# Two-layer recurrent and attention mixer model with dense and expert feed-forward

A Trainium2 kernel in Tile, and a series of changes to it. Each change is traced through the code, then its result is given.

The kernel carries 256 tokens of width 1024 through two layers of mixers, output projection, cross-attention and feed-forward, held as token-major `xt` and as feature-major hi and lo parts `xh` and `xl`. `chunk` loads a weight piece by DMA into a `raw` ring, splits it into `whi` and `wlo`, and `mm3` sums three products of the parts in one PSUM tile. In `moe`, router logits give each token two experts, matmuls with `strict` and `ones` count each token's position within its expert, and `order` sorts the experts by load, expert 0 ahead of all, so that busy ones stand at even places. `gather` builds one-hot slot matrices from `self.slots` and `self.pos` and collects the tokens of up to two experts at a time. Tile derives waits from tile accesses, and a tile takes a slot of its tag once the earlier holder's accessors are done.

## The inputs

The reference program's inputs, by name, type and shape:

~~~text
x: float32 [1, 256, 1024]
mem: float32 [1, 256, 1024]
mem_ln_g: float32 [1024]
mem_ln_b: float32 [1024]
w_in_0: float32 [1024, 7952]
b_in_0: float32 [7952]
m_conv_0: float32 [4, 512]
m_norm_0: float32 [512]
m_up_0: float32 [512, 1024]
f_up_0: float32 [512, 1024]
r_mu_0: float32 [1792]
r_wbias_0: float32 [512]
r_wB_0: float32 [64, 512]
r_abias_0: float32 [512]
r_aB_0: float32 [64, 512]
r_gB_0: float32 [128, 512]
r_kk_0: float32 [512]
r_ka_0: float32 [512]
r_rk_0: float32 [512]
r_ln_g_0: float32 [512]
r_ln_b_0: float32 [512]
r_up_0: float32 [512, 1024]
w_out_0: float32 [1024, 1024]
ln1_g_0: float32 [1024]
ln1_b_0: float32 [1024]
x_wq_0: float32 [1024, 1024]
x_wkv_0: float32 [1024, 2048]
x_wo_0: float32 [1024, 1024]
ln2_g_0: float32 [1024]
ln2_b_0: float32 [1024]
ff_wgu_0: float32 [1024, 5632]
ff_wd_0: float32 [2816, 1024]
ln3_g_0: float32 [1024]
ln3_b_0: float32 [1024]
w_in_1: float32 [1024, 7984]
b_in_1: float32 [7984]
m_conv_1: float32 [4, 512]
m_norm_1: float32 [512]
m_up_1: float32 [512, 1024]
f_up_1: float32 [512, 1024]
r_mu_1: float32 [1824]
r_wbias_1: float32 [512]
r_wB_1: float32 [64, 512]
r_abias_1: float32 [512]
r_aB_1: float32 [64, 512]
r_vbias_1: float32 [512]
r_vB_1: float32 [32, 512]
r_gB_1: float32 [128, 512]
r_kk_1: float32 [512]
r_ka_1: float32 [512]
r_rk_1: float32 [512]
r_ln_g_1: float32 [512]
r_ln_b_1: float32 [512]
r_up_1: float32 [512, 1024]
w_out_1: float32 [1024, 1024]
ln1_g_1: float32 [1024]
ln1_b_1: float32 [1024]
x_wq_1: float32 [1024, 1024]
x_wkv_1: float32 [1024, 2048]
x_wo_1: float32 [1024, 1024]
ln2_g_1: float32 [1024]
ln2_b_1: float32 [1024]
ex_router_1: float32 [1024, 8]
ex_router_b_1: float32 [8]
ex_wgu_1: float32 [8, 1024, 7168]
ex_wd_1: float32 [8, 3584, 1024]
ln3_g_1: float32 [1024]
ln3_b_1: float32 [1024]
~~~

## The kernel

This version passes the check below. Parts that the changes do not touch are left out, as marked.

~~~python
import math
from contextlib import ExitStack
import numpy as np
import concourse.bass as bass
import concourse.tile as tile
from concourse import mybir
F32 = mybir.dt.float32
F32R = mybir.dt.float32r
BF = mybir.dt.bfloat16
U8 = mybir.dt.uint8
U32 = mybir.dt.uint32
AF = mybir.ActivationFunctionType
OP = mybir.AluOpType
AX = mybir.AxisListType
PSUM = bass.MemoryType.PSUM
P = 128
D = 1024
S = 256
KD = D // P
RW = 512
DFF = 2816
KF = DFF // P
NE = 8
DFE = 3584
KE = DFE // P
GE = DFE // 512
ALPHA = (2.0 * 2) ** 0.25
LN_EPS = 1e-5
HN_EPS = 1e-6
GN_EPS = 64e-5
DECAY = math.exp(-0.5)
NEG = -30000.0
# ... lines 33 to 43 left out
def small_tile(get, like):
    z = [np.zeros(like + (n,), np.float32) for n in (32, 28, 28, 24)]
    v = get('r_vres') if get('r_vres') is not None else z[0]
    return np.concatenate([v, get('m_i'), z[1], get('m_f'), z[2], get('f_f'), z[3]], axis=-1)
AHEAD = 2000
ASIDE = 3
FIRST = 65536.0
RAWS = 6
XGS = 5
ORDER = 'm p0 q0 p1 q1 c0 f p2 q2 p3 q3 x g0 g1 c1 h2 g2'.split()
def fm_order():
    out = ['A', 'B', 'C']
    for o in ORDER:
        if o[0] == 'p':
            out += [f'r_{t}{o[1]}' for t in 'rkv']
        elif o == 'm':
            out += [f'm_qk{j}' for j in range(4)]
        elif o == 'f':
            out += [f'f_{t}{j}' for t in 'qk' for j in range(4)]
    return out
FM_TILES = fm_order()
MIXED = ['A', 'B', 'C'] + [f'r_{t}{j}' for j in range(4) for t in 'rkv']
def fm_tile(name, get, like):
    if name == 'A':
        return np.concatenate([get('r_w'), get('r_a')], axis=-1)
    if name == 'B':
        return get('r_g')
    if name == 'C':
        return small_tile(get, like)
    j = int(name[-1])
    return get(name[:-1])[..., j * P:(j + 1) * P]
def chunked(w, n):
    k, c = w.shape
    return np.ascontiguousarray(w.reshape(k // P, P, c // n, n).transpose(2, 1, 0, 3)).reshape(c // n, P, -1)
def row_chunked(w, r):
    k, c = w.shape
    return np.ascontiguousarray(w.reshape(k // (r * P), r, P, c).transpose(0, 2, 1, 3)).reshape(k // (r * P), P, -1)
VEC_SPEC = {}
# ... lines 82 to 97 left out
def pack(inputs):
    I = {k: np.asarray(v) for k, v in inputs.items()}
    A = {}
# ... lines 101 to 104 left out
    def put(name, vec):
        o, w = spec[name]
        pv[:, o:o + w] = vec.reshape(w, P).T
    for l in range(2):
# ... lines 109 to 111 left out
        def gw(n):
            return W[:, lay[n][0]:lay[n][1]] if n in lay else None
        def gb(n):
            return b[lay[n][0]:lay[n][1]] if n in lay else None
        def gm(n):
            if n not in lay:
                return None
            if n[0] != 'r':
                return np.zeros((lay[n][1] - lay[n][0],), np.float32)
            return mu[lay[n][0] - r0:lay[n][1] - r0]
# ... lines 122 to 160 left out
CST = {}
# ... lines 162 to 179 left out
class Model:
    def __init__(self, ctx, tc, A, out, dbg=None):
        self.ctx, self.tc, self.nc, self.A, self.out, self.dbg = ctx, tc, tc.nc, A, out, dbg or {}
    def dump(self, name, ap):
        if name in self.dbg:
            if ap.dtype == F32R:
                ap = ap.bitcast(F32)
            self.nc.gpsimd.dma_start(self.dbg[name], ap)
    def setup(self, ip):
        nc, tc, ctx, A = self.nc, self.tc, self.ctx, self.A
        self.cp = ctx.enter_context(tc.tile_pool(name="const", bufs=1))
        self.xp = ctx.enter_context(tc.tile_pool(name="resid", bufs=1))
        self.stat = ctx.enter_context(tc.tile_pool(name="stat", bufs=4))
        constants()
        ncst, nall = CST['incl'][0], CST['negts'][0] + P
        self.ident = self.cp.tile([P, P], F32, name="ident")
        self.cst = self.cp.tile([P, ncst - P], F32, name="cst")
        npv = column_table()['size'][0]
        self.pv = self.cp.tile([P, npv], F32, name="pv")
# ... lines 199 to 201 left out
        self.pvh = self.cp.tile([P, npv], F32, name="pvh")
        nc.vector.tensor_scalar(self.pvh, self.pv, 0.5, None, op0=OP.mult)
        self.pvc = self.cp.tile([P, 8], F32, name="pvc")
# ... lines 205 to 208 left out
        self.pvo = self.cp.tile([P, npv], F32, name="pvo")
        self.mub = self.cp.tile([P, 2 * n], F32, name="mub")
# ... lines 211 to 214 left out
        self.identb = self.cp.tile([P, P], BF, name="identb")
        nc.vector.tensor_copy(self.identb, self.ident)
        self.negst = self.cp.tile([P, P], BF, name="negst")
        self.negts = self.cp.tile([P, P], BF, name="negts")
        self.keep = self.cp.tile([P, 4, P], U8, name="keep")
        t = ip.tile([P, 3, P], F32, name="cst2")
# ... lines 221 to 225 left out
        self.mhalf = self.cp.tile([P, 16], F32, name="mhalf")
        nc.vector.memset(self.mhalf, -0.5)
        zero = self.cp.tile([P, 1], F32, name="zero")
        nc.vector.memset(zero, 0.0)
        self.zeros = zero.to_broadcast([P, S])
    def c(self, name):
        o, w = CST[name]
        return self.cst[:, o - P:o - P + w]
    def v(self, name, j=0, t=None):
        o, w = VEC_SPEC[name]
        return (self.pv if t is None else t)[:, o + j:o + j + 1]
    def chunk(self, src, kt, n):
        nc, e = self.nc, kt * n
        pool, nraw = self._turn(0)
        raw = pool.tile([P, 1024], F32, name="raw", tag="raw", bufs=nraw)
        pool, nparts = self._turn(1)
        hi = pool.tile([P, 1024], F32R, name="whi", tag="whi", bufs=nparts)
        lo = pool.tile([P, 1024], F32R, name="wlo", tag="wlo", bufs=nparts)
        nc.sync.dma_start(raw[:, :e], src)
        nc.scalar.copy(hi[:, :e], raw[:, :e])
        eng = nc.gpsimd if self.aside and self.aside.pop(0) else nc.vector
        eng.tensor_tensor(lo[:, :e], raw[:, :e], hi[:, :e].bitcast(F32), op=OP.subtract)
        f = lambda t: t[:, :e].rearrange("p (k n) -> p k n", k=kt)
        return f(hi), f(lo)
    def stream(self, ctx, raw, parts, side="left"):
        pool = ctx.enter_context(self.tc.tile_pool(name=f"stream_{side}", bufs=1, side=side, reuse_waits="tile"))
        self.ring(ctx, [pool, raw], [pool, parts])
    def ring(self, ctx, *slots):
        self.rings.append(slots)
        self.used.update({id(r): [self.count] * r[1] for r in slots})
        ctx.callback(lambda: self.rings.remove(slots))
    def _turn(self, i):
        r = min((r[i] for r in self.rings if len(r) > i), key=lambda r: self.used[id(r)][0])
        self.count += 1
        self.used[id(r)] = self.used[id(r)][1:] + [self.count]
        return r
    def psum(self, ctx, side="left", **banks):
        for n in 'grapyto':
            setattr(self, n + 'p', ctx.enter_context(self.tc.tile_pool(
                name="ps_" + n, bufs=banks[n], space=PSUM, side=side, reuse_waits="tile")) if n in banks else None)
    def mm3(self, ps, wh, wl, xh, xl, kt, w_stat, wsl, xsl, first=True, last=True):
        nc = self.nc
        n = 0
        for k in range(kt):
            for a, b in ((wh, xh), (wh, xl), (wl, xh)):
                w, x = a[:, k, wsl], b[:, k, xsl]
                l, r = (w, x) if w_stat else (x, w)
                nc.tensor.matmul(ps, l, r, start=first and n == 0, stop=last and n == 3 * kt - 1)
                n += 1
    def split(self, hi, lo, src):
        self.nc.scalar.copy(hi, src)
        self.nc.vector.tensor_tensor(lo, src, hi.bitcast(F32), op=OP.subtract)
    def to_fm(self, pp, xt, xh, xl, tt, h):
        nc = self.nc
        ps = pp.tile([P, 4, P], F32, name="tp", tag="t")
        for k in range(4):
            nc.tensor.transpose(ps[:, k], xt[:, (4 * h + k) * P:(4 * h + k + 1) * P], self.ident)
        o = (slice(None), slice(4 * h, 4 * h + 4), slice(tt * P, (tt + 1) * P))
        self.split(xh[o], xl[o], ps)
    def load_ln(self, name):
        t = self.rs.tile([P, 2, D], F32, name="lngb")
        self.nc.sync.dma_start(t, self.A[name].to_broadcast([P, 2, D]))
        return t[:, 0], t[:, 1]
    def moments(self, r, half=None):
        nc = self.nc
        st = self.stat.tile([P, 12], F32, name="lnst")
        for h in range(2):
            if half:
                half(h)
            nc.vector.bn_stats(st[:, 6 * h:6 * h + 6], r[:, h * 512:(h + 1) * 512])
        mv = self.stat.tile([P, 2], F32, name="lnmv")
        nc.vector.bn_aggr(mv, st)
        ve = self.stat.tile([P, 2], F32, name="lnve")
        nc.vector.tensor_scalar(ve[:, 0:1], mv[:, 1:2], LN_EPS, None, op0=OP.add)
        nc.gpsimd.tensor_tensor(ve[:, 1:2], ve[:, 0:1], self.mhalf[:, 0:1], op=OP.pow)
        return mv[:, 0:1], ve[:, 1:2]
    def layer_norm(self, r, out, gb, half=None, then=None):
        nc = self.nc
        mean, rstd = self.moments(r, half)
        for h in range(2):
            s = slice(h * 512, (h + 1) * 512)
            nc.vector.scalar_tensor_tensor(out[:, s], r[:, s], mean, gb[0][:, s], op0=OP.subtract, op1=OP.mult)
            nc.vector.scalar_tensor_tensor(out[:, s], out[:, s], rstd, gb[1][:, s], op0=OP.mult, op1=OP.add)
            if then:
                then(h)
    def residual(self, tt, ps, gb, xh, xl):
        nc, xt = self.nc, self.xt
        r = self.rs.tile([P, D], F32, name="lnr", bufs=2)
        def add(h):
            s = slice(h * 512, (h + 1) * 512)
            nc.vector.scalar_tensor_tensor(r[:, s], xt[:, tt, s], ALPHA, ps[h], op0=OP.mult, op1=OP.add)
        self.layer_norm(r, xt[:, tt], gb, add, lambda h: self.to_fm(self.tp, xt[:, tt], xh, xl, tt, h))
    def out_proj(self, W, xs, tail, lname, xh, xl, done=None, mid=None):
        n = W.shape[0]
        ps = [[self.op.tile([P, 512], F32, name="ops", tag="o") for h in range(2)] for tt in range(2)]
        def part(k, w, tt, h):
            self.mm3(ps[tt][h], *w, *xs(k), 1, False, slice(h * 512, (h + 1) * 512), slice(tt * P, (tt + 1) * P),
                     first=k == 0, last=k == n - 1)
        for k in range(n - tail):
            w = self.chunk(W[k], 1, D)
            for tt in range(2):
                for h in range(2):
                    part(k, w, tt, h)
        ws = [self.chunk(W[k], 1, D) for k in range(n - tail, n)]
        if mid:
            mid()
        gb = self.load_ln(lname)
        self.aside = [False] * (7 - tail) + [True] * ASIDE
        for tt in range(2):
            for h in range(2):
                for i, w in enumerate(ws):
                    part(n - tail + i, w, tt, h)
            self.residual(tt, ps[tt], gb, xh, xl)
            if done:
                done(tt)
    def attention(self, l, xh, xl, v_first, lc):
        tc, nc, A = self.tc, self.nc, self.A
        with ExitStack() as ctx:
            hp = ctx.enter_context(tc.tile_pool(name="mx_h", bufs=1, reuse_waits="tile"))
            self.acc = hp.tile([P, KD, S], F32, name="acc")
            with ExitStack() as c2:
                self.psum(c2, g=2, r=2, a=2, p=1, y=1)
                self.tp = self.ap
                self.wk = wk = c2.enter_context(tc.tile_pool(name="mx_w", bufs=1, reuse_waits="tile"))
                self._mixer_heads(l, xh, xl, v_first)
            self.dump(f'merged{l}', self.acc)
            self.rs = lc.enter_context(tc.tile_pool(name="xres", bufs=1, side="right", reuse_waits="tile"))
            self.stream(lc, 4, 4, side="right")
            with ExitStack() as c2:
                self.psum(c2, g=2, t=2, o=4)
                wk = c2.enter_context(tc.tile_pool(name="x_w", bufs=1, reuse_waits="tile"))
                self.xt = self.rs.tile([P, 2, D], F32, name="xt")
                mh = wk.tile([P, KD, S], F32R, name="mgh", tag="oh")
                ml = wk.tile([P, KD, S], F32R, name="mgl", tag="ol")
                for q in range(4):
                    o = (slice(None), slice(2 * q, 2 * q + 2))
                    nc.scalar.activation(mh[o], self.acc[o], AF.Copy, scale=0.5)
                    nc.vector.scalar_tensor_tensor(ml[o], self.acc[o], 0.5, mh[o].bitcast(F32), op0=OP.mult,
                                                   op1=OP.subtract)
                memp = (ctx if l else lc).enter_context(tc.tile_pool(name="mem", bufs=1, side="right", reuse_waits="tile"))
                self.mem = [memp.tile([P, KD, S], F32R, name=f"mem{i}") for i in range(2)]
                vt = wk.tile([P, 2, D], F32, name="vt")
                kT = wk.tile([P, KD, S], F32, name="kT")
                def memory():
                    for tt in range(2):
                        nc.sync.dma_start(self.xt[:, tt], (self.xd if l else A['x'])[:, tt])
                    nc.sync.dma_start(kT, self.memT)
                    for q in range(4):
                        o = (slice(None), slice(2 * q, 2 * q + 2))
                        self.split(*[m[o] for m in self.mem], kT[o])
                self.out_proj(A[f'w_out_{l}'], lambda k: (mh[:, k:k + 1], ml[:, k:k + 1]), 4, f'ln1_{l}', xh, xl,
                              mid=memory)
                self.dump(f'x1_{l}', self.xt)
                if self.dbg.get('stop') != 3 * l + 1:
                    self.cross(l, wk, xh, xl, vt, kT)
    def _heads_out(self):
        return [self.wk.tile([P, 4, S], F32R, name=n, tag=n, bufs=2) for n in ("hTh", "hTl")]
    def _mix(self, l, ps, out, name, i):
        nc = self.nc
        mu = self.v(f'mu.{name}.{l}')
        nc.scalar.activation(out[:, i], ps, AF.Identity, bias=self.v(f'b.{name}.{l}'), scale=self.v(f'mu.{name}.{l}', 0, self.pvo))
        nc.vector.scalar_tensor_tensor(out[:, i, 1:], ps[:, :S - 1], mu, out[:, i, 1:], op0=OP.mult, op1=OP.add)
    def _mix_first(self, l, out, name):
        o = (MIXED.index(name) + len(MIXED) * l)
        self.nc.vector.tensor_tensor(out[:, :, 0], out[:, :, 0], self.mub[:, o:o + 3], op=OP.subtract)
    def _mixer_heads(self, l, xh, xl, v_first):
        nc, wk, gp = self.nc, self.wk, self.gp
        A = self.A
        full = slice(0, S)
        def fm(*names):
            for i, t in enumerate(names):
                if i % 2 == 0:
                    ps = gp.tile([P, 2, S], F32, name="fps", tag="g")
                w = self.chunk(A[f'w_fm_{l}'][FM_TILES.index(t)], KD, P)
                self.mm3(ps[:, i % 2], *w, xh, xl, KD, True, slice(0, P), full)
                yield i, t, ps[:, i % 2]
        def tm(n):
            ps = [gp.tile([P, RW], F32, name="fps", tag="g") for _ in range(2)]
# ... lines 404 to 410 left out
        self.wa = wk.tile([P, RW], F32, name="wa")
        nc.scalar.dma_start(self.wa, A[f'r_wa_{l}'])
        self.gB = wk.tile([P, RW], F32, name="gB")
        nc.scalar.dma_start(self.gB, A[f'r_gB_{l}'])
        def bias_tm(i):
            t = wk.tile([P, RW], F32, name="b_tm", bufs=1)
            nc.scalar.dma_start(t, A[f'b_tm_{l}'][:, i * RW:(i + 1) * RW].to_broadcast([P, RW]))
            return t
        self.grams = []
        for i in range(8):
            g = wk.tile([P, 512], F32, name=f"gram{i}")
            nc.gpsimd.memset(g, 0.0)
            self.grams.append(g)
        mm = wk.tile([P, 3, S], F32, name="mm")
# ... lines 425 to 437 left out
        def pair(j):
            x = wk.tile([P, 3, S], F32, name="rx", tag="rx", bufs=4)
            for i, t, ps in fm(*[f'r_{t}{j}' for t in 'rkv']):
                self._mix(l, ps, x, t, i)
            self._mix_first(l, x, f'r_r{j}')
            mixed[j] = x
        hm = {}
        def mlstm():
            qk = wk.tile([P, 4, S], F32, name="mqk", tag="w4", bufs=4)
            for j, _, ps in fm(*[f'm_qk{j}' for j in range(4)]):
                u = wk.tile([P, S + 3], F32, name="cu", tag="cu", bufs=2)
                nc.gpsimd.memset(u[:, 0:3], 0.0)
                nc.scalar.activation(u[:, 3:], ps, AF.Identity, bias=self.v(f'b.m_qk{j}.{l}'))
                y = wk.tile([P, S], F32, name="cy", tag="c1", bufs=3)
# ... lines 452 to 455 left out
                th = wk.tile([P, S], F32, name="cth", tag="c1", bufs=3)
                nc.scalar.activation(th, y, AF.Tanh, scale=0.5)
                nc.vector.scalar_tensor_tensor(qk[:, j], th, 1.0, y, op0=OP.add, op1=OP.mult)
            v1 = wk.tile([P, 2, 4, P + 1], F32, name="mv1", tag="w4", bufs=4)
# ... lines 460 to 465 left out
            mo = wk.tile([P, 2, RW], F32, name="mo", tag="w4", bufs=4)
# ... lines 467 to 476 left out
        def fox():
            fq = wk.tile([P, 4, S], F32, name="fq", tag="w4", bufs=4)
            fk = wk.tile([P, 4, S], F32, name="fk", tag="w4", bufs=4)
            fv = wk.tile([P, 2, RW], F32, name="fv", tag="w4", bufs=4)
# ... lines 481 to 525 left out
    def _gate_rows(self, l, pc):
        nc, wk = self.nc, self.wk
        lo = slice(64, 128)
        t = wk.tile([P, 3, S], F32, name="lsg", tag="rx", bufs=4)
# ... lines 530 to 533 left out
        q = wk.tile([P, S], F32, name="grow")
# ... lines 535 to 541 left out
        ps = self.tp.tile([P, 2, P], F32, name="tp", tag="a")
        for tt in range(2):
            nc.tensor.transpose(ps[:, tt], q[:, tt * P:(tt + 1) * P], self.ident)
        self.qc = wk.tile([P, 2, P], F32, name="gcol")
        nc.scalar.copy(self.qc, ps)
        em = wk.tile([P, 2, 4], F32, name="gem")
        nc.vector.tensor_tensor(em, self.qc[:, :, 32:36], self.qc[:, :, 64:68], op=OP.add)
        self.em = wk.tile([P, 2, 4], F32, name="gem2")
        nc.scalar.activation(self.em, em, AF.Exp, scale=-1.0)
        self.dump(f'grow{l}', q)
    def _bcast(self, name, h):
        return self.c(name)[:, h:h + 1].to_broadcast([P, P])
    def _mlstm(self, l, qk, v1, mo, mh, ml):
        nc, wk = self.nc, self.wk
        num = wk.tile([P, 2, 4, P + 1], F32, name="mnum", tag="w4", bufs=4)
        for h in range(4):
            j, r = h // 2, slice((h % 2) * 64, (h % 2) * 64 + 64)
            cb = self.ap.tile([P, 384], F32, name="mcb", tag="a")
# ... lines 560 to 564 left out
            w = wk.tile([P, 384], F32, name="mw", tag="w15", bufs=2)
# ... lines 566 to 568 left out
            sc = self.ap.tile([P, 384], F32, name="msc", tag="a")
# ... lines 570 to 572 left out
            nm = self.ap.tile([P, 2, P + 1], F32, name="mnm", tag="a")
# ... lines 574 to 578 left out
        st = self.stat.tile([P, 8, 6], F32, name="mst", bufs=1)
        mv = self.stat.tile([P, 8, 2], F32, name="mmv", bufs=1)
# ... lines 581 to 583 left out
        t = self.stat.tile([P, 4, 8], F32, name="mtt", bufs=1)
# ... lines 585 to 600 left out
        for k in range(4):
            ps = self.tp.tile([P, 2, P], F32, name="tp", tag="a")
# ... lines 603 to 608 left out
    def _fox(self, l, fq, fk, fv, fh, fl):
        nc, wk = self.nc, self.wk
        for j in range(4):
            pts = []
            for hh in range(2):
# ... lines 614 to 616 left out
                lg = self.ap.tile([P, 384], F32, name="flg", tag="a")
# ... lines 618 to 623 left out
                m = self.stat.tile([P, 6], F32, name="fm")
# ... lines 625 to 627 left out
                p = wk.tile([P, 384], F32, name="fp", tag="w15", bufs=2)
                sm = self.stat.tile([P, 4], F32, name="fs")
# ... lines 630 to 636 left out
                pt = self.ap.tile([P, 384], F32, name="fpt", tag="a")
                for i in range(3):
                    nc.tensor.transpose(pt[:, i * P:(i + 1) * P], p[:, i * P:(i + 1) * P], self.ident)
                ptb = wk.tile([P, 384], F32, name="fptb", bufs=2)
                nc.scalar.copy(ptb, pt)
                pts.append(ptb)
            ot = self.ap.tile([P, S], F32, name="fot", tag="a")
# ... lines 644 to 648 left out
    def _rwkv_pre(self, l, j, x, v_first):
# ... lines 650 to 652 left out
        d = wk.tile([P, 3, S], F32, name="rdc", tag="rdc", bufs=1)
        r, k, v = x[:, 0], x[:, 1], x[:, 2]
        zw = pp.tile([P, S], F32, name="rzw", tag="p")
        za = pp.tile([P, S], F32, name="rza", tag="p")
        nc.tensor.matmul(zw, self.wa[0:64, cols], self.thw, start=True, stop=True)
        nc.tensor.matmul(za, self.wa[64:128, cols], self.ra, start=True, stop=True)
        lw = wk.tile([P, S], F32, name="lw", tag="lw", bufs=1)
        a = wk.tile([P, S], F32, name="ra", tag="ra", bufs=1)
# ... lines 661 to 665 left out
        else:
            vp = pp.tile([P, S], F32, name="rvp", tag="p")
            vB = wk.tile([32, P], F32, name="vB")
# ... lines 669 to 677 left out
        kr = wk.tile([P, S], F32, name="kr", tag="kr", bufs=1)
# ... lines 679 to 681 left out
        sp = pp.tile([P, 512], F32, name="rss", tag="p")
        for tt in range(2):
            nc.tensor.matmul(sp[:, 2 * tt:2 * tt + 2], sq[:, tt * P:(tt + 1) * P], self.c('hsel'), start=True, stop=True)
        ss = self.stat.tile([P, 8], F32, name="rssb")
# ... lines 686 to 700 left out
        bon = wk.tile([P, S], F32, name="bon", tag="bon", bufs=4)
        nc.vector.scalar_tensor_tensor(bon, r, vec(f'r_rk.{l}', j), k, op0=OP.mult, op1=OP.mult)
        bp = pp.tile([P, S], F32, name="rbp", tag="p")
        nc.tensor.matmul(bp, self.c('blk'), bon, start=True, stop=True)
        nc.vector.tensor_tensor(bon, bp, v, op=OP.mult)
        L = wk.tile([P, 2, P + 1], F32, name="rL", tag="rL", bufs=1)
        ei = wk.tile([P, 2, P], F32, name="rei", tag="rei", bufs=1)
        lm = self.stat.tile([P, 4], F32, name="rlm")
# ... lines 709 to 718 left out
        KR = wk.tile([P, 2, 2, P], F32, name="KR", tag="KR", bufs=4)
        BX = wk.tile([P, 2, 2, P], F32, name="BX", tag="BX", bufs=2)
# ... lines 721 to 725 left out
        vp = pp.tile([P, 4, P], F32, name="rtp", tag="p")
# ... lines 727 to 729 left out
        vt = wk.tile([P, 4, P], F32, name="vt", tag="vt", bufs=4)
        nc.scalar.copy(vt, vp)
        return KR, BX, vt, bon, lm
    def _rwkv_chain(self, l, pairs, yfull):
# ... lines 734 to 736 left out
        M = []
        for j, (KR, BX, vt, bon, lm) in pairs:
            for hh in range(2):
                q = slice(hh * 64, hh * 64 + 64)
                for c in range(2):
                    g = rp.tile([P, 4, P], F32, name="rg", tag="r")
# ... lines 743 to 749 left out
        ZX = wk.tile([P, n, 2, P], F32, name="ZX", tag="ZX", bufs=1)
        WT = wk.tile([P, n, P], F32, name="WT", tag="WT", bufs=1)
        m16 = self.c('m16')
        b16 = wk.tile([P, n, 16], F32, name="b16", tag="b16", bufs=1)
# ... lines 754 to 758 left out
        z = wk.tile([P, n, 16], F32, name="z16", tag="z16", bufs=1)
        zt = wk.tile([P, n, 16], F32, name="zt16", tag="zt16", bufs=1)
        nc.gpsimd.tensor_scalar(z, self.c('ndel')[:, None, :].to_broadcast([P, n, 16]), -1.0, None, op0=OP.mult)
        for t in range(15):
            bb = wk.tile([P, n, 16], F32, name="bb", tag="bb", bufs=5)
# ... lines 764 to 772 left out
        for g in range(0, n, 4):
            zp = rp.tile([P, 4, P], F32, name="rzz", tag="r")
# ... lines 775 to 777 left out
        for lv in range(4, 7):
            for g in range(0, n, 4):
                wp = rp.tile([P, 4, P], F32, name="rw", tag="r")
# ... lines 781 to 785 left out
            for g in range(0, n, 4):
                zp = rp.tile([P, 2, 4, 64], F32, name="rzz", tag="r")
# ... lines 788 to 798 left out
        yp = self.yp.tile([P, np_, 2, P], F32, name="ry", tag="y")
        un = rr = wk.tile([P, np_, 2, P], F32, name="un", tag="un", bufs=1)
        stt = wk.tile([P, np_, P], F32, name="rst", tag="rst", bufs=1)
        heads = [slice(0, 64), slice(64, 128)]
        for c in range(2):
            ups = []
            for p, (j, (KR, BX, vt, bon, lm)) in enumerate(pairs):
                up = rp.tile([P, 2, P], F32, name="ru", tag="r")
# ... lines 807 to 817 left out
            for p, (j, (KR, BX, vt, bon, lm)) in enumerate(pairs):
                if c == 0:
                    s1 = rp.tile([P, P], F32, name="rs1", tag="r")
# ... lines 821 to 829 left out
        for p, (j, (KR, BX, vt, bon, lm)) in enumerate(pairs):
            cols = slice(j * P, (j + 1) * P)
            st = self.stat.tile([P, 4, 6], F32, name="yst")
            mv = self.stat.tile([P, 4, 2], F32, name="ymv")
            ve = self.stat.tile([P, 2, 4], F32, name="yve")
            yn = wk.tile([P, 2, P], F32, name="yn", tag="yn", bufs=1)
# ... lines 836 to 844 left out
            yt = rp.tile([P, 2, S], F32, name="ryt", tag="r")
# ... lines 846 to 851 left out
    def _gates(self, l, xh, xl, b):
        nc, gp = self.nc, self.gp
        out = []
        for c in range(4):
            gps = gp.tile([P, 2, S], F32, name="fps", tag="g")
            if c % 2 == 0:
                th = self.wk.tile([P, 4, S], F32, name="gth", tag="w4", bufs=4)
# ... lines 859 to 865 left out
    def _merge(self, l, first, uname, gates, hh, hl):
        nc, gp = self.nc, self.gp
        for c in range(4):
            ups = gp.tile([P, 2, S], F32, name="ups", tag="g")
# ... lines 870 to 880 left out
    def memory(self):
        nc, A, wk = self.nc, self.A, self.wk
        r = wk.tile([P, 2, D], F32, name="mem", tag="ZX", bufs=1)
        for tt in range(2):
            nc.scalar.dma_start(r[:, tt], A['mem'][:, tt])
            mean, rstd = self.moments(r[:, tt])
            nc.vector.tensor_scalar(r[:, tt], r[:, tt], mean, rstd, op0=OP.subtract, op1=OP.mult)
        for h in range(2):
            mt = wk.tile([P, 4, S], F32, name="memT", tag="WT", bufs=1)
            for q in range(2):
                ps = self.tp.tile([P, 2, S], F32, name="mtp", tag="a")
                for i in range(2):
                    k = 4 * h + 2 * q + i
                    for tt in range(2):
                        nc.tensor.transpose(ps[:, i, tt * P:(tt + 1) * P], r[:, tt, k * P:(k + 1) * P], self.ident)
                    nc.scalar.activation(mt[:, 2 * q + i], ps[:, i], AF.Identity, bias=self.v('mem_b', k),
                                         scale=self.v('mem_g', k))
            nc.scalar.dma_start(self.memT[:, 4 * h:4 * h + 4], mt)
    def keys(self, l, c, kT):
        ps = self.gp.tile([P, 2, S], F32, name="xps", tag="g")
        for i in range(2):
            w = self.chunk(self.A[f'x_wk_{l}'][2 * c + i], KD, P)
            self.mm3(ps[:, i], *w, *self.mem, KD, True, slice(0, P), slice(0, S))
            self.nc.scalar.copy(kT[:, i], ps[:, i])
    def keys_ahead(self, wk, cs):
        for c in cs:
            t = wk.tile([P, 2, S], F32, name="kTa", tag="qT", bufs=2)
            self.keys(1, c, t)
            self.nc.scalar.dma_start(self.kT1[:, 2 * c:2 * c + 2], t)
    def values(self, l, n, vt):
        ps = [self.gp.tile([P, 512], F32, name="xps", tag="g") for _ in range(2)]
# ... lines 912 to 920 left out
    def cross(self, l, wk, xh, xl, vt, kT):
# ... lines 922 to 930 left out
        oh = wk.tile([P, KD, S], F32R, name="oh", tag="oh")
        ol = wk.tile([P, KD, S], F32R, name="ol", tag="ol")
        def attend(h, p):
            pt = self.tp.tile([P, 2, S], F32, name="xpt", tag="t")
# ... lines 935 to 937 left out
            ptb = wk.tile([P, 2, S], F32, name="xptb", bufs=2)
            nc.scalar.copy(ptb, pt)
            po = gp.tile([P, 2, S], F32, name="xo", tag="g")
# ... lines 941 to 946 left out
        for h in range(4):
            ps = gp.tile([P, 2, S], F32, name="xps", tag="g")
            qT = wk.tile([P, 2, S], F32, name="qT", bufs=2)
# ... lines 950 to 953 left out
            lg = op.tile([P, 2, S], F32, name="xlg", tag="o")
# ... lines 955 to 958 left out
            m = self.stat.tile([P, 4], F32, name="xm")
            nc.vector.tensor_reduce(m[:, 0:2], lg, axis=AX.X, op=OP.max, negate=True)
            nc.vector.tensor_scalar(m[:, 2:4], m[:, 0:2], 0.0625, None, op0=OP.mult)
            p = wk.tile([P, 2, S], F32, name="xp", bufs=4)
            sm = self.stat.tile([P, 4], F32, name="xs")
# ... lines 964 to 981 left out
    def dense(self, l, xh, xl):
        tc, nc, A = self.tc, self.nc, self.A
        full = slice(0, S)
        with ExitStack() as ctx:
            self.psum(ctx, g=3, t=1, o=4)
            gp = self.gp
            wk = ctx.enter_context(tc.tile_pool(name="d_w", bufs=1, reuse_waits="tile"))
            hh = wk.tile([P, KF, S], F32R, name="hh")
            hl = wk.tile([P, KF, S], F32R, name="hl")
            for c in range(KF // 2):
                gps = gp.tile([P, 2, S], F32, name="dps", tag="g")
                ups = gp.tile([P, 2, S], F32, name="dps", tag="g")
# ... lines 994 to 997 left out
                t = wk.tile([P, 2, S], F32, name="dsl", bufs=2)
# ... lines 999 to 1005 left out
    def moe(self, l, xh, xl):
        tc, nc, A = self.tc, self.nc, self.A
        xt = self.xt
        with ExitStack() as ctx:
            pool = lambda n: ctx.enter_context(tc.tile_pool(name=n, bufs=1, reuse_waits="tile"))
            self.bp, self.rawp, wk = pool("e_b"), pool("e_raw"), pool("e_w")
            self.ewk = wk
            self.psum(ctx, g=2, a=4, t=2)
            tp = self.tp
            self.ring(ctx, [self.rawp, RAWS])
            rw = wk.tile([P, KD, NE], F32, name="rw")
            rwp = wk.tile([P, KD, 2, NE], F32R, name="rwp")
            rb = wk.tile([P, NE], F32, name="rb")
            nc.scalar.dma_start(rw, A['router'])
            nc.scalar.dma_start(rb, A['router_b'].to_broadcast([P, NE]))
            self.split(rwp[:, :, 0], rwp[:, :, 1], rw)
            it2 = self.slots = wk.tile([P, 2, P], F32, name="eit")
            nc.gpsimd.iota(it2[:, 0], pattern=[[1, P]], base=0, channel_multiplier=0, allow_small_or_imprecise_dtypes=True)
            it = it2[:, 0]
            for i in range(2):
                nc.gpsimd.tensor_copy(it2[:, 1, i * 64:(i + 1) * 64], it[:, 0:64])
            ones = wk.tile([P, P], F32, name="eones")
            nc.gpsimd.memset(ones, 1.0)
            tie = wk.tile([P, NE], F32, name="etie")
            nc.gpsimd.tensor_scalar(tie, it[:, :NE], 0.0625, None, op0=OP.mult)
            nc.gpsimd.memset(tie[:, 0:1], FIRST)
            self.caps = caps = wk.tile([P, 2, NE], F32, name="ecaps")
            for i, half in enumerate((slice(0, NE // 2), slice(NE // 2, NE))):
# ... lines 1034 to 1036 left out
            lg = wk.tile([P, 2, NE], F32, name="elg")
            mx = wk.tile([P, 2, NE], F32, name="emx")
            ix = wk.tile([P, 2, NE], U32, name="eix")
            ixf = wk.tile([P, 2, NE], F32, name="eixf")
            oh = wk.tile([P, 2, 2, NE], F32, name="eoh")
            sel = wk.tile([P, 2, NE], F32, name="esel")
            pos = wk.tile([P, 2, NE], F32, name="epos")
            pp = tp.tile([P, 5, NE], F32, name="epp", tag="t")
            for tt in range(2):
                lp = self.gp.tile([P, 2, NE], F32, name="elp", tag="g")
                for k in range(KD):
                    for part in (xh, xl):
                        nc.tensor.matmul(lp.rearrange("p a b -> p (a b)"), part[:, k, tt * P:(tt + 1) * P],
                                         rwp[:, k].rearrange("p a b -> p (a b)"), start=k == 0 and part is xh,
                                         stop=k == KD - 1 and part is xl)
                nc.vector.tensor_tensor(lg[:, tt], lp[:, 0], rb, op=OP.add)
                nc.vector.tensor_tensor(lg[:, tt], lg[:, tt], lp[:, 1], op=OP.add)
                nc.vector.max(mx[:, tt], lg[:, tt])
                nc.vector.max_index(ix[:, tt], mx[:, tt], lg[:, tt])
                nc.vector.tensor_copy(ixf[:, tt], ix[:, tt])
                for k in range(2):
                    nc.vector.tensor_scalar(oh[:, tt, k], it[:, :NE], ixf[:, tt, k:k + 1], None, op0=OP.is_equal)
                nc.vector.tensor_tensor(sel[:, tt], oh[:, tt, 0], oh[:, tt, 1], op=OP.add)
            for tt in range(2):
                if tt:
                    nc.tensor.matmul(pp[:, 1], ones, sel[:, 0], start=True, stop=False)
                nc.tensor.matmul(pp[:, tt], self.c('strict'), sel[:, tt], start=tt == 0, stop=True)
                nc.vector.scalar_tensor_tensor(pos[:, tt], pp[:, tt], 1.0, sel[:, tt], op0=OP.add, op1=OP.mult)
                nc.vector.tensor_scalar(pos[:, tt], pos[:, tt], -1.0, None, op0=OP.add)
            for tt in range(2):
                nc.tensor.matmul(pp[:, 2], ones, sel[:, tt], start=tt == 0, stop=tt == 1)
            th = self.xp.tile([P, 2, D], F32R, name="xth", tag="xf", bufs=2)
            tl = self.xp.tile([P, 2, D], F32R, name="xtl", tag="xf", bufs=2)
            for h in range(2):
                for tt in range(2):
                    o = (slice(None), tt, slice(h * 512, (h + 1) * 512))
                    nc.scalar.copy(th[o], xt[o])
                    nc.gpsimd.tensor_tensor(tl[o], xt[o], th[o].bitcast(F32), op=OP.subtract)
            def order():
                u = wk.tile([P, NE], F32, name="eu")
                srt = wk.tile([P, NE], F32, name="esrt")
                self.ids = ids = wk.tile([P, NE], U32, name="eids")
                turn = wk.tile([P, NE], F32, name="eturn")
                M = wk.tile([P, NE, NE], F32, name="eM")
                nc.vector.tensor_tensor(u, pp[:, 2], tie, op=OP.add)
                nc.vector.max(srt, u)
                nc.vector.max_index(ids, srt, u)
                nc.vector.tensor_copy(turn.rearrange("p (b a) -> p b a", a=2), ids.rearrange("p (a b) -> p b a", a=2))
                nc.vector.tensor_tensor(M, turn.rearrange("p (e o) -> p e o", o=1).to_broadcast([P, NE, NE]),
                                        it[:, None, :NE].to_broadcast([P, NE, NE]), op=OP.is_equal)
                def in_turn(out, src):
                    pr = wk.tile([P, 2, NE, NE], F32, name="epr", bufs=2)
                    nc.vector.tensor_tensor(pr, src[:, :, None, :].to_broadcast([P, 2, NE, NE]),
                                            M[:, None].to_broadcast([P, 2, NE, NE]), op=OP.mult)
                    nc.vector.tensor_reduce(out, pr, axis=AX.X, op=OP.add)
                self.pos = wk.tile([P, 2, NE], F32, name="epos2")
                in_turn(self.pos, pos)
                w = wk.tile([P, 4, 2], F32, name="ewt")
                nc.vector.tensor_tensor(w[:, 0], mx[:, :, 1], mx[:, :, 0], op=OP.subtract)
                nc.scalar.activation(w[:, 1], w[:, 0], AF.Exp)
                nc.vector.tensor_scalar(w[:, 2], w[:, 1], 1.0, None, op0=OP.add)
                nc.vector.reciprocal(w[:, 2], w[:, 2])
                nc.vector.tensor_tensor(w[:, 3], w[:, 1], w[:, 2], op=OP.mult)
                comb = wk.tile([P, 2, NE], F32, name="ecomb")
                for tt in range(2):
                    nc.vector.tensor_scalar(comb[:, tt], oh[:, tt, 0], w[:, 2, tt:tt + 1], None, op0=OP.mult)
                    nc.vector.scalar_tensor_tensor(comb[:, tt], oh[:, tt, 1], w[:, 3, tt:tt + 1], comb[:, tt],
                                                   op0=OP.mult, op1=OP.add)
                self.comb = wk.tile([P, 2, NE], F32, name="ecomb2")
                in_turn(self.comb, comb)
                over = wk.tile([P, NE + 1], F32, name="eover")
                nc.vector.tensor_tensor(over[:, :NE], srt, caps[:, 0], op=OP.subtract)
                nc.vector.tensor_reduce(over[:, NE:], over[:, :NE], axis=AX.X, op=OP.max)
                self.most = wk.tile([1, 1], U32, name="ecni")
                nc.vector.tensor_scalar(self.most, over[0:1, NE:], 0.0, None, op0=OP.max)
            def final(gb):
                for tt in range(2):
                    y = self.rs.tile([P, D], F32, name="y", tag="lnr", bufs=2)
                    self.layer_norm(xt[:, tt], y, gb, None, lambda h: nc.sync.dma_start(
                        self.out[:, tt, h * 512:(h + 1) * 512], y[:, h * 512:(h + 1) * 512]))
# ... lines 1117 to 1121 left out
    def raw_chunk(self, src):
        pool, nraw = self._turn(0)
        raw = pool.tile([P, 1024], F32, name="raw", tag="raw", bufs=nraw)
        self.nc.sync.dma_start(raw, src)
        return raw
    def experts(self, blk, th, tl, then=None):
# ... lines 1128 to 1133 left out
        def gather(j, lo=0, hi=2, b=None):
            b = b or self.bp.tile([P, 4, S], F32R, name="epb", tag="b", bufs=2)
            pb, pbt = b[:, 0:2].rearrange("p t (i n) -> p t i n", i=2), b[:, 2:4]
            n, e = hi - lo, slice(j + lo, j + hi)
            for tt in range(2):
                slots = self.slots[:, 0:1].to_broadcast([P, n, P]) if blk else self.slots[:, lo:hi]
                nc.vector.tensor_tensor(pb[:, tt, lo:hi], slots,
                                        self.pos[:, tt, e].rearrange("p (e o) -> p e o", o=1).to_broadcast([P, n, P]),
                                        op=OP.is_equal)
            pf = pb.bitcast(F32)
            x = {}
            for i in range(lo, hi):
                t = [wk.tile([P, KD, P], F32R, name=nm, tag="xg", bufs=XGS) for nm in (("xgs",) if small(j + i) else
                                                                                   ("xgh", "xgl"))]
                x[i] = [t[0][:, :, 0:64], t[0][:, :, 64:P], t[0]] if small(j + i) else t
            for k in range(0, KD, 2):
                for part, src in enumerate((th, tl)):
                    ps = tp.tile([P, 2, 2 * P], F32, name="eg", tag="t")
                    for kk in range(2):
                        o = slice((k + kk) * P, (k + kk + 1) * P)
                        for tt in range(2):
                            nc.tensor.matmul(ps[:, kk, :n * P], src[:, tt, o],
                                             pb[:, tt, lo:hi].rearrange("p a b -> p (a b)"), start=tt == 0, stop=tt == 1)
                    for i in range(lo, hi):
                        w = 64 if small(j + i) else P
                        nc.scalar.copy(x[i][part][:, k:k + 2], ps[:, :, (i - lo) * P:(i - lo) * P + w])
            ps = tp.tile([P, 2, S], F32, name="ept", tag="t")
            for i in range(lo, hi):
                for tt in range(2):
                    nc.tensor.transpose(ps[:, i, tt * P:(tt + 1) * P], pf[:, tt, i], self.ident)
            nc.scalar.copy(pbt[:, lo:hi], ps[:, lo:hi])
            for i in range(lo, hi):
                xg[j + i] = (x[i], pf[:, :, i], pbt[:, i])
            return b
        def expert(j):
# ... lines 1169 to 1178 left out
            acc = [self.ap.tile([P, 512], F32, name="eacc", tag="a") for _ in range(2)]
            def block(i, c):
                ps = gp.tile([P, 512], F32, name="egu", tag="g")
                for q in range(4):
                    wh, wl = self.chunk(wgu(i * GE + c, q), 2, 512)
                    if not small(j):
                        k = slice(2 * q, 2 * q + 2)
                        self.mm3(ps, wh, wl, x[0][:, k], x[1][:, k], 2, False, slice(0, 512), slice(0, P),
                                 first=q == 0, last=q == 3)
                        continue
                    for kk in range(2):
                        for n, part in enumerate((wh, wl)):
                            nc.tensor.matmul(ps, x[2][:, 2 * q + kk], part[:, kk], start=q + kk + n == 0,
                                             stop=q == 3 and kk == 1 and n == 1)
                if not small(j):
                    return ps
                f = wk.tile([64, 512], F32, name="efold")
                nc.scalar.copy(f, ps[64:P])
                nc.vector.tensor_tensor(f, f, ps[0:64], op=OP.add)
                return f
# ... lines 1199 to 1218 left out
            for c in range(GE):
# ... lines 1220 to 1228 left out
                pt = tp.tile([P, 4, P], F32, name="eht", tag="t")
                for i in range(4):
                    nc.tensor.transpose(pt[:, i], sl[:, j % 2, c % 2, i * P:(i + 1) * P], self.ident)
                if small(j):
                    ht = [wk.tile([P, 2, P], F32, name="ehf", tag="ehf", bufs=2),
                          wk.tile([P, 2, 2, 64], F32R, name="ehs", tag="ehs", bufs=2)]
                    nc.scalar.copy(ht[0], pt[:, 0:2])
                    self.split(ht[1][:, :, 0], ht[1][:, :, 1], pt[:, 2:4, 0:64])
                else:
                    ht = wk.tile([P, 2, 4, P], F32R, name="ehl", tag="eh", bufs=2)
# ... lines 1239 to 1241 left out
            if j == NE - 1:
                gb = [self.rawp.tile([P, D], F32, name="lngb", tag="raw", bufs=RAWS) for _ in range(2)]
# ... lines 1244 to 1246 left out
            cp = tp.tile([P, NE], F32, name="ecp", tag="t")
            for tt in range(2):
                nc.tensor.matmul(cp, pf[:, tt], self.comb[:, tt], start=tt == 0, stop=tt == 1)
            cg = self.stat.tile([P, NE], F32, name="ecg")
            nc.vector.tensor_copy(cg, cp)
            yh = self.rs.tile([P, D], F32R, name="eyh", tag="lnr", bufs=2)
            yl = self.rs.tile([P, D], F32R, name="eyl", tag="lnr", bufs=2)
# ... lines 1254 to 1258 left out
            for tt in range(2):
                for h in range(2):
                    s = slice(h * 512, (h + 1) * 512)
                    ps = tp.tile([P, 512], F32, name="esc", tag="t")
# ... lines 1263 to 1267 left out
        sl = self.rs.tile([P, 2, 2, 512], F32, name="esl", tag="lngb")
        if not blk:
            for i in range(2):
                nc.gpsimd.memset(sl[64:P, 1, i], 0.0)
        b = gather(0, 0, 1)
        if then:
            then()
        gather(0, 1, 2, b)
# ... lines 1276 to 1286 left out
    def run(self):
        nc, tc, A = self.nc, self.tc, self.A
        ic = ExitStack()
        ip = ic.enter_context(tc.tile_pool(name="x0", bufs=1, side="right", reuse_waits="tile"))
        xt = ip.tile([P, 2, D], F32, name="xt0")
# ... lines 1292 to 1295 left out
        dp = self.ctx.enter_context(tc.tile_pool(name="dram", bufs=1, space=bass.MemoryType.DRAM))
        self.xd = dp.tile([P, 2, D], F32, name="xd")
        vf = dp.tile([P, 4, S], F32, name="vfirst")
        self.memT = dp.tile([P, KD, S], F32, name="memT")
        self.kT1 = dp.tile([P, KD, S], F32, name="kT1")
        xh = xp.tile([P, KD, S], F32R, name="xh", tag="xf", bufs=2)
        xl = xp.tile([P, KD, S], F32R, name="xl", tag="xf", bufs=2)
        with ic:
            self.psum(ic, side="right", t=2)
            for tt in range(2):
                for h in range(2):
                    self.to_fm(self.tp, xt[:, tt], xh, xl, tt, h)
        self.rings, self.aside, self.used, self.count = [], [], {}, 0
        self.stream(self.ctx, 3, 3)
        stop = self.dbg.get('stop', 99)
        for l in range(2):
# ... lines 1312 to 1318 left out
def body(tc, A, out, dbg=None):
    with ExitStack() as ctx:
        Model(ctx, tc, A, out, dbg).run()
def kernel(**inputs):
# ... lines 1323 to 1326 left out
    A = {n: nc.dram_tensor("in_" + n, a.shape, mybir.dt.from_np(a.dtype), kind="ExternalInput").ap()
         for n, a in arrays.items()}
    out = nc.dram_tensor("out", [P, 2, D], F32, kind="ExternalOutput").ap()
# ... lines 1330 to 1334 left out
~~~

## The check

Each version is built for the chip and then run in the instruction-level simulator with its race detector on. The run must end, and the outputs must be finite and agree with the reference within bounds. A version can fail by a data race (a PSUM bank conflict among them), a semaphore race, a deadlock, NaN or inf, wrong values, a read of memory that it has not written, or a refusal by the build. The simulator fills memory that was never written with NaN and refuses most reads of bytes that still belong to an earlier tile. Tile gives a tile its slot at its first write; tiles of one tag take their slots in the order in which the code first writes them, while other ready work may be reordered; a deadlock over slots is found when the kernel is built.

## Change 1, to the kernel above

~~~diff
--- before.py
+++ after.py
@@ -1020,10 +1020,10 @@
             nc.scalar.dma_start(rb, A['router_b'].to_broadcast([P, NE]))
             self.split(rwp[:, :, 0], rwp[:, :, 1], rw)
             it2 = self.slots = wk.tile([P, 2, P], F32, name="eit")
-            nc.gpsimd.iota(it2[:, 0], pattern=[[1, P]], base=0, channel_multiplier=0, allow_small_or_imprecise_dtypes=True)
-            it = it2[:, 0]
+            nc.gpsimd.iota(it2[:, 1], pattern=[[1, P]], base=0, channel_multiplier=0, allow_small_or_imprecise_dtypes=True)
+            it = it2[:, 1]
             for i in range(2):
-                nc.gpsimd.tensor_copy(it2[:, 1, i * 64:(i + 1) * 64], it[:, 0:64])
+                nc.gpsimd.tensor_copy(it2[:, 0, i * 64:(i + 1) * 64], it[:, 0:64])
             ones = wk.tile([P, P], F32, name="eones")
             nc.gpsimd.memset(ones, 1.0)
             tie = wk.tile([P, NE], F32, name="etie")
~~~

The change swaps the halves of the slots tile eit: the iota over 0..127 now goes to it2[:, 1], and its first 64 values, repeated, to it2[:, 0]. Two things are to be checked: whether self.slots[:, lo:hi] and self.slots[:, 0:1] in gather give each expert the slot numbers its tokens need, and whether every other reader of it still sees 0 upward.

With `blk` zero, `gather` compares `self.pos` against `self.slots[:, lo:hi]`, so an even place uses half 0 and an odd place half 1. Positions run from 0 upward in each expert. `turn` puts `ids[0]` to `ids[3]`, the front of the sorted order, at even places, and `nc.gpsimd.memset(sl[64:P, 1, i], 0.0)` shows that the odd place is the 64-row one.

Half 0 now reads 0 to 63 twice. For an even place, which copies `w = P` columns, position p below 64 matches columns p and p + 64, and a position of 64 or more matches none. `pbt` then holds two ones in that token's column, and `cp` weights both slots. `FIRST` gives place 0 to expert 0, which takes at most 256 of the 512 assignments, so `ids[1]` at place 2 has at least 37 tokens. Each is gathered twice or not at all.

The other readers hold: `it` moves with the iota, so `it[:, :NE]` is still 0 to 7 in `tie`, `oh` and `M`. The routed sums come out wrong.

Verdict: it gives wrong values.

Result: the version gave wrong values.

~~~text
output 0 (1, 256, 1024): relative error 1.114e-01 (under 2e-2 is asked for); farthest at (0, 159, 669): 2.807278871536255 for 0.8681100010871887
~~~

## Change 2, to the kernel above

~~~diff
--- before.py
+++ after.py
@@ -46,7 +46,6 @@
     v = get('r_vres') if get('r_vres') is not None else z[0]
     return np.concatenate([v, get('m_i'), z[1], get('m_f'), z[2], get('f_f'), z[3]], axis=-1)
 AHEAD = 2000
-ASIDE = 3
 FIRST = 65536.0
 RAWS = 6
 XGS = 5
@@ -243,8 +242,7 @@
         lo = pool.tile([P, 1024], F32R, name="wlo", tag="wlo", bufs=nparts)
         nc.sync.dma_start(raw[:, :e], src)
         nc.scalar.copy(hi[:, :e], raw[:, :e])
-        eng = nc.gpsimd if self.aside and self.aside.pop(0) else nc.vector
-        eng.tensor_tensor(lo[:, :e], raw[:, :e], hi[:, :e].bitcast(F32), op=OP.subtract)
+        nc.vector.tensor_tensor(lo[:, :e], raw[:, :e], hi[:, :e].bitcast(F32), op=OP.subtract)
         f = lambda t: t[:, :e].rearrange("p (k n) -> p k n", k=kt)
         return f(hi), f(lo)
     def stream(self, ctx, raw, parts, side="left"):
@@ -266,8 +264,8 @@
     def mm3(self, ps, wh, wl, xh, xl, kt, w_stat, wsl, xsl, first=True, last=True):
         nc = self.nc
         n = 0
-        for k in range(kt):
-            for a, b in ((wh, xh), (wh, xl), (wl, xh)):
+        for a, b in ((wh, xh), (wh, xl), (wl, xh)):
+            for k in range(kt):
                 w, x = a[:, k, wsl], b[:, k, xsl]
                 l, r = (w, x) if w_stat else (x, w)
                 nc.tensor.matmul(ps, l, r, start=first and n == 0, stop=last and n == 3 * kt - 1)
@@ -330,7 +328,6 @@
         if mid:
             mid()
         gb = self.load_ln(lname)
-        self.aside = [False] * (7 - tail) + [True] * ASIDE
         for tt in range(2):
             for h in range(2):
                 for i, w in enumerate(ws):
@@ -1071,7 +1068,10 @@
                 for tt in range(2):
                     o = (slice(None), tt, slice(h * 512, (h + 1) * 512))
                     nc.scalar.copy(th[o], xt[o])
-                    nc.gpsimd.tensor_tensor(tl[o], xt[o], th[o].bitcast(F32), op=OP.subtract)
+            for h in range(2):
+                for tt in range(2):
+                    o = (slice(None), tt, slice(h * 512, (h + 1) * 512))
+                    nc.vector.tensor_tensor(tl[o], xt[o], th[o].bitcast(F32), op=OP.subtract)
             def order():
                 u = wk.tile([P, NE], F32, name="eu")
                 srt = wk.tile([P, NE], F32, name="esrt")
@@ -1186,8 +1186,8 @@
                         self.mm3(ps, wh, wl, x[0][:, k], x[1][:, k], 2, False, slice(0, 512), slice(0, P),
                                  first=q == 0, last=q == 3)
                         continue
-                    for kk in range(2):
-                        for n, part in enumerate((wh, wl)):
+                    for n, part in enumerate((wh, wl)):
+                        for kk in range(2):
                             nc.tensor.matmul(ps, x[2][:, 2 * q + kk], part[:, kk], start=q + kk + n == 0,
                                              stop=q == 3 and kk == 1 and n == 1)
                 if not small(j):
@@ -1305,7 +1305,7 @@
             for tt in range(2):
                 for h in range(2):
                     self.to_fm(self.tp, xt[:, tt], xh, xl, tt, h)
-        self.rings, self.aside, self.used, self.count = [], [], {}, 0
+        self.rings, self.used, self.count = [], {}, 0
         self.stream(self.ctx, 3, 3)
         stop = self.dbg.get('stop', 99)
         for l in range(2):
~~~

The change removes ASIDE and self.aside, moves the lo and tl subtractions to the vector engine, and makes k the inner loop in mm3 and kk in the small-expert block. Two things are to be checked: whether start and stop still fall on only the first and last matmul of each sum into ps, and whether no remaining line reads ASIDE or self.aside.

In `mm3` the counter `n` runs from 0 to `3 * kt - 1` across both loops, whichever is inner, so `n == 0` marks the first matmul and `n == 3 * kt - 1` the last. With `kt` = 8 that is 24 matmuls per sum. In `block` it is 6 for each `q`, joined by `first=q == 0` and `last=q == 3`. In the small branch `q + kk + n == 0` holds only at the first of 16 matmuls, and `q == 3 and kk == 1 and n == 1` only at the last. The products are the same; only their order of addition differs.

`ASIDE` was read in `self.aside = [False] * (7 - tail) + [True] * ASIDE`, and `self.aside` in the `eng =` line of `chunk`. Both lines go, together with the constant and the initial list. `lo` is subtracted after `nc.scalar.copy` writes `hi`, an order Tile takes from the tile accesses. In the code all four pieces of `th` are written before `tl`, so the two slots of tag `xf` are still taken in the order `th`, `tl`.

Verdict: it passes the check.

Result: the version passed the check.

## Change 3, on top of change 2

~~~diff
--- before.py
+++ after.py
@@ -1038,28 +1038,32 @@
             oh = wk.tile([P, 2, 2, NE], F32, name="eoh")
             sel = wk.tile([P, 2, NE], F32, name="esel")
             pos = wk.tile([P, 2, NE], F32, name="epos")
+            fold = wk.tile([2 * NE, NE], F32, name="efd")
+            nc.gpsimd.tensor_tensor(fold, self.ident[:2 * NE, :NE], self.ident[:2 * NE, NE:2 * NE], op=OP.add)
             pp = tp.tile([P, 5, NE], F32, name="epp", tag="t")
             for tt in range(2):
-                lp = self.gp.tile([P, 2, NE], F32, name="elp", tag="g")
+                lt = self.gp.tile([2 * NE, P], F32, name="elt", tag="g")
                 for k in range(KD):
                     for part in (xh, xl):
-                        nc.tensor.matmul(lp.rearrange("p a b -> p (a b)"), part[:, k, tt * P:(tt + 1) * P],
-                                         rwp[:, k].rearrange("p a b -> p (a b)"), start=k == 0 and part is xh,
-                                         stop=k == KD - 1 and part is xl)
-                nc.vector.tensor_tensor(lg[:, tt], lp[:, 0], rb, op=OP.add)
-                nc.vector.tensor_tensor(lg[:, tt], lg[:, tt], lp[:, 1], op=OP.add)
+                        nc.tensor.matmul(lt, rwp[:, k].rearrange("p a b -> p (a b)"), part[:, k, tt * P:(tt + 1) * P],
+                                         start=k == 0 and part is xh, stop=k == KD - 1 and part is xl)
+                ls = wk.tile([2 * NE, P], F32, name="els", bufs=2)
+                nc.scalar.copy(ls, lt)
+                nc.tensor.matmul(pp[:, 3 + tt], ls, fold, start=True, stop=True)
+                nc.vector.tensor_tensor(lg[:, tt], pp[:, 3 + tt], rb, op=OP.add)
                 nc.vector.max(mx[:, tt], lg[:, tt])
                 nc.vector.max_index(ix[:, tt], mx[:, tt], lg[:, tt])
-                nc.vector.tensor_copy(ixf[:, tt], ix[:, tt])
-                for k in range(2):
-                    nc.vector.tensor_scalar(oh[:, tt, k], it[:, :NE], ixf[:, tt, k:k + 1], None, op0=OP.is_equal)
-                nc.vector.tensor_tensor(sel[:, tt], oh[:, tt, 0], oh[:, tt, 1], op=OP.add)
+            nc.vector.tensor_copy(ixf, ix)
+            for k in range(2):
+                nc.vector.tensor_tensor(oh[:, :, k], it[:, None, :NE].to_broadcast([P, 2, NE]),
+                                        ixf[:, :, k:k + 1].to_broadcast([P, 2, NE]), op=OP.is_equal)
+            nc.vector.tensor_tensor(sel, oh[:, :, 0], oh[:, :, 1], op=OP.add)
             for tt in range(2):
                 if tt:
                     nc.tensor.matmul(pp[:, 1], ones, sel[:, 0], start=True, stop=False)
                 nc.tensor.matmul(pp[:, tt], self.c('strict'), sel[:, tt], start=tt == 0, stop=True)
-                nc.vector.scalar_tensor_tensor(pos[:, tt], pp[:, tt], 1.0, sel[:, tt], op0=OP.add, op1=OP.mult)
-                nc.vector.tensor_scalar(pos[:, tt], pos[:, tt], -1.0, None, op0=OP.add)
+            nc.vector.scalar_tensor_tensor(pos, pp[:, 0:2], 1.0, sel, op0=OP.add, op1=OP.mult)
+            nc.vector.tensor_scalar(pos, pos, -1.0, None, op0=OP.add)
             for tt in range(2):
                 nc.tensor.matmul(pp[:, 2], ones, sel[:, tt], start=tt == 0, stop=tt == 1)
             th = self.xp.tile([P, 2, D], F32R, name="xth", tag="xf", bufs=2)
~~~

The change computes router logits transposed into lt, folds both router parts back through a matmul with fold into pp[:, 3 + tt], and batches the one-hot and position steps. Two things are to be checked: whether no start=True matmul in pp's bank interrupts a sum still open there, and whether ls times fold yields each token's two-part logit sum in expert order.

In `pp`'s bank the first writes are now `pp[:, 3]` and `pp[:, 4]`, each a whole sum in one matmul with `start=True, stop=True`. `sel` needs the logits of both halves, so both are written and read before the `strict` matmuls. `pp[:, 1]` opens with `ones` and closes with `strict` directly after it, and `pp[:, 2]` runs its two matmuls later; Tile keeps accesses to one bank of a tile in order. The Trainium skill's PSUM page says that a starting matmul clears the written bits of the bank and leaves its data, so `pp[:, 0:2]` is intact when `pos` reads it.

`lt` is `rwp[:, k]` transposed times the tokens: 16 rows, row 8a + e for part a and expert e. `fold` adds the identity's columns 0 to 7 and 8 to 15 over 16 rows, so column e has ones at rows e and e + 8. `ls` transposed times `fold` is therefore, per token, the sum of both parts in expert order. `oh[:, :, k]` compares `it` with `ixf[:, :, k:k + 1]` for both halves at once, element for element.

Verdict: it passes the check.

Result: the version passed the check.
